# A change to a kernel

A Trainium2 kernel in raw Bass. Each change is traced through the code before it is run; then its result is given, and at the end why.

## The inputs

From the reference program:

~~~python
D_MODEL = 1024
BATCH = 1
SEQ = 2048
DEPTH = 1
D_MIX = D_MODEL
D_POOL = D_MIX // 2
D_SGU = D_MIX - D_POOL
POOL_WINDOWS = (2, 4, 8, 16)
N_POOL_GROUPS = len(POOL_WINDOWS)
POOL_GROUP = D_POOL // N_POOL_GROUPS
N_SGU_HEADS = 4
SGU_HEAD = D_SGU // N_SGU_HEADS
CHUNK = 128
SPLITS = (D_POOL, 2 * D_POOL, 2 * D_POOL + D_SGU, 2 * D_POOL + 2 * D_SGU)
D_IN_PROJ = 2 * D_POOL + 3 * D_SGU
DEEPNORM_ALPHA = (2.0 * DEPTH) ** 0.25
DEEPNORM_BETA = (8.0 * DEPTH) ** -0.25
LN_EPS = 1e-5
kernel_name = "hybrid_pool_sgu_deepnorm_adaln"
_drawn_inputs = setup_inputs
def setup_inputs(seed: int = 0) -> dict:
    key = jax.random.key(seed)
    ks = jax.random.split(key, 16)
    f32 = jnp.float32
    x = jax.random.normal(ks[0], (BATCH, SEQ, D_MODEL), f32)
    c = jax.random.normal(ks[1], (BATCH, D_MODEL), f32)
    w_ada = jax.random.normal(ks[2], (DEPTH, D_MODEL, 3 * D_MODEL), f32) * (0.5 * D_MODEL ** -0.5)
    b_ada = jax.random.normal(ks[3], (DEPTH, 3 * D_MODEL), f32) * 0.02
    w_in = jax.random.normal(ks[4], (DEPTH, D_MODEL, D_IN_PROJ), f32) * D_MODEL ** -0.5
    w_pool = jax.random.normal(ks[5], (DEPTH, N_POOL_GROUPS, POOL_GROUP, POOL_GROUP), f32) * POOL_GROUP ** -0.5
    pool_scale = 1.0 + 0.1 * jax.random.normal(ks[6], (DEPTH, D_POOL), f32)
    sgu_ln_g = 1.0 + 0.1 * jax.random.normal(ks[7], (DEPTH, N_SGU_HEADS, SGU_HEAD), f32)
    sgu_ln_b = 0.02 * jax.random.normal(ks[8], (DEPTH, N_SGU_HEADS, SGU_HEAD), f32)
    w_sgu = jax.random.normal(ks[9], (DEPTH, N_SGU_HEADS, CHUNK, CHUNK), f32) * CHUNK ** -0.5
    b_sgu = 1.0 + 0.1 * jax.random.normal(ks[10], (DEPTH, N_SGU_HEADS, CHUNK), f32)
    w_out = jax.random.normal(ks[11], (DEPTH, D_MIX, D_MODEL), f32) * (D_MIX ** -0.5 * DEEPNORM_BETA)
    ln_g = 1.0 + 0.1 * jax.random.normal(ks[12], (DEPTH, D_MODEL), f32)
    ln_b = 0.02 * jax.random.normal(ks[13], (DEPTH, D_MODEL), f32)
    return {"x": x, "c": c, "w_ada": w_ada, "b_ada": b_ada, "w_in": w_in,
            "w_pool": w_pool, "pool_scale": pool_scale, "sgu_ln_g": sgu_ln_g,
            "sgu_ln_b": sgu_ln_b, "w_sgu": w_sgu, "b_sgu": b_sgu, "w_out": w_out,
            "ln_g": ln_g, "ln_b": ln_b}
def setup_inputs(seed=0):
    import zlib
    import numpy as np
    out = dict(_drawn_inputs(seed))
    spreads = {}
    factors = {'b_ada': 8.0,
     'pool_scale': 8.0,
     'sgu_ln_g': 8.0,
     'sgu_ln_b': 64.0,
     'b_sgu': 8.0,
     'ln_b': 2.772}
    for name, (base, spread) in spreads.items():
        noise = np.random.default_rng([zlib.crc32(name.encode()), seed]).standard_normal(out[name].shape)
        drawn = base * np.exp(spread * noise) if base else spread * noise
        out[name] = __import__('jax').numpy.asarray(drawn.astype(out[name].dtype))
    for name, factor in factors.items():
        out[name] = (out[name] * factor).astype(out[name].dtype)
    return out
~~~

## The kernel

This version passes the check below. Parts that the changes do not touch are left out, as marked.

~~~python
from contextlib import ExitStack
import concourse.bass as bass
from concourse import mybir
ALU = mybir.AluOpType
ACT = mybir.ActivationFunctionType
F32 = mybir.dt.float32
F32R = mybir.dt.float32r
P = 128
T = 512
TILES = T // P
G = 4
WINDOWS = (2, 4, 8, 16)
HALO = 16
EPS = 1e-5
V_UNITS = 4
IN_UNITS = V_UNITS + 4 * G
OUT_UNITS = 8
UNITS = IN_UNITS + OUT_UNITS
FAST = (1, 2)
PRODUCTS = 7
FAST_UNITS = IN_UNITS + 2 * PRODUCTS
PARTS = ((0, 0, 0, 0), (0, 1, 1, 0), (1, 2, 2, 0), (1, 3, 3, 0), (2, 4, 0, 0), (2, 5, 1, 0), (3, 6, 2, 1), (3, 7, 3, 1),
# ... lines 23 to 28 stand in the diff
MOD_COLS = 16
SGU_AFTER = (8, 10, 14, 17)
# ... lines 31 to 35 left out
EARLY = (0, 4, 5, 6, 1, 2, 3, 7)
EARLY_CHANNEL = (4, 5, 6)
EARLY_LANDING = {0: 2, 4: 0, 5: 1, 6: 3, 1: 2, 2: 0, 3: 1, 7: 3}
FIRST_LOOP = 8
XA_UNITS = tuple(V_UNITS + 4 * g for g in range(G))
FOLD_AFTER = {6: 1, 8: 2, 10: 3}
XA_ALONE = (12, 16)
# ... lines 43 to 47 left out
QUARTER = 256
# ... lines 49 to 63 left out
class Steps:
    def __init__(self, sem, per_chunk):
        self.sem, self.per_chunk, self.n = sem, per_chunk, per_chunk
    def begin(self, chunk):
        assert self.n == self.per_chunk
        self.chunk, self.n = chunk, 0
    def then(self, eng, instruction):
        self.n += 1
        instruction.then_inc(self.sem, 1)
        eng.wait_ge(self.sem, self.chunk * self.per_chunk + self.n)
def hybrid_layer(nc, x, x_channels, w_units, mod_units, vectors, b_gate, ln_g, ln_b, b_sgu, w_pool, w_sgu, out):
    D = x.shape[1]
    KT = D // P
    HALF = D // 2
# ... lines 78 to 84 left out
    out_units = nc.dram_tensor("out_units", [PRODUCTS, 2, P, D], F32).ap()
    xa_units = nc.dram_tensor("xa_units", [G, P, D], F32).ap()
    with ExitStack() as ctx:
        def sb(name, shape, dt=F32):
            return ctx.enter_context(nc.sbuf_tensor(name, shape, dt))
        def sem(name):
            return ctx.enter_context(nc.semaphore(name))
        hH, hL = sb("h_high", [P, KT, T], F32R), sb("h_low", [P, KT, T], F32R)
        yH, yL = sb("y_high", [P, KT, T], F32R), sb("y_low", [P, KT, T], F32R)
        wF = sb("w_float", [P, F_SLOTS, 1024])
        wH, wL = sb("w_high", [P, S_SLOTS, 1024], F32R), sb("w_low", [P, S_SLOTS, 1024], F32R)
        xn = sb("x_norm", [P, TILES, D])
        z = sb("z", [P, TILES, D])
        lngB, lnbB, gateB = sb("ln_g_rows", [P, D]), sb("ln_b_rows", [P, D]), sb("gate_rows", [P, D])
        gv = sb("v_gelu", [P, TILES, T])
        wS, mS = sb("w_spare", [P, 1024]), sb("mod_spare", [P, 2, 1024])
        meanB, rstdB = sb("x_mean_rows", [P, T])[:, :], sb("x_rstd_rows", [P, T])[:, :]
        wt = sb("w_sgu_turned", [P, G * P])
        wpF = sb("w_pool", [P, G * P])
# ... lines 104 to 112 left out
        mixed = sb("mixed", [P, T])
# ... lines 114 to 130 left out
        aH, aL = sb("ys_high", [P, G, T // 2], F32R), sb("ys_low", [P, G, T // 2], F32R)
        macc = gv
        lastH, lastL = [t[:, :, :].rearrange("p k t -> p (k t)").rearrange("p (s n) -> p s n", n=1024)
                        for t in (hH, hL)]
        lst = sb("last_stats", [P, 4, 6])
# ... lines 136 to 147 stand in the diff
        z_stored = [sem(f"z_stored{j}") for j in range(TILES)]
        vec_landed, small_landed, rows_landed = sem("vec_landed"), sem("small_landed"), sem("rows_landed")
        wsgu_landed, bgate_landed = sem("wsgu_landed"), sem("b_gate_landed")
        const_ready, ident_zero, mask_ready = sem("const_ready"), sem("ident_zero"), sem("mask_ready")
        x_rstd, v_rstd, z_rstd = sem("x_rstd_ready"), sem("v_rstd_ready"), sem("z_rstd_ready")
# ... lines 153 to 159 stand in the diff
        mod_multiplied, mod_used = sem("mod_unit_used_by_tensor"), sem("mod_unit_used_by_vector")
# ... lines 161 to 166 left out
        xa_landed = [sem(f"xa_landed{i}") for i in range(len(XA_ALONE))]
        xa_stored, pool_landed = sem("xa_stored"), sem("w_pool_landed")
        gate_summed, gate_ready = sem("gate_summed"), sem("gate_ready")
# ... lines 170 to 181 left out
        sgu_done = sem("sgu_product_done")
        yp_ready, yp_high, yp_low = sem("yp_ready"), sem("yp_high_ready"), sem("yp_low_ready")
        ys_summed, ys_mixed, ys_ready = sem("sgu_summed"), sem("sgu_mixed"), sem("ys_ready")
# ... lines 185 to 191 stand in the diff
        part_read = sem("product_added_to_z")
# ... lines 193 to 195 left out
        pool_steps = Steps(sem("pool_steps"), sum(range(2, 2 + G)))
        v_steps, x_steps = Steps(sem("v_steps"), 2 * TILES), Steps(sem("x_steps"), 2 * TILES)
        z_steps = [Steps(sem("z_first_half_steps"), TILES), Steps(sem("z_second_half_steps"), 4 * TILES)]
        def wait(eng, s, value):
            if not isinstance(value, int) or value > 0:
                eng.wait_ge(s, value)
# ... lines 202 to 204 left out
        def units(c):
            return FAST_UNITS if c in FAST else UNITS
        def base(c):
            return sum(units(i) for i in range(c))
        def own(c, n):
            return (c, n) if n < units(c) else (c + 1, n - units(c))
        def low_loaded(c, n):
            return c > 0 and n < IN_UNITS
        def lows(c, n):
            return n + 1 if c == 0 else UNITS + sum(units(i) - IN_UNITS for i in range(1, c)) + n - IN_UNITS + 1
        def low_loads(c, n):
            before = sum(1 for i in range(1, c) for u in range(IN_UNITS) if (base(i) + u) % S_SLOTS == (base(c) + n) % S_SLOTS)
            return before + n // S_SLOTS + 1
        def classic(c):
            return sum(1 for i in range(c) if i not in FAST)
# ... lines 220 to 225 left out
        def early_w(unit):
            if unit < V_UNITS:
                return tuple(t[:, 2 * unit:2 * unit + 2, :].rearrange("p a b -> p (a b)") for t in (yH, yL))
# ... lines 229 to 243 stand in the diff
            return (B[:, 0, :], B[:, 1, :]) if g == 0 else (A[:, 0, :], A[:, 1, :])
        def mod_column(k):
            return k + 1 if k < SINGLE else 3 + k // 2
        def w_of(c, n):
            if c == 0 and n in EARLY:
                return early_w(n)
            return wH[:, (base(c) + n) % S_SLOTS, :], wL[:, (base(c) + n) % S_SLOTS, :]
# ... lines 251 to 259 stand in the diff
            return X_STATS_IN, X_ROWS_IN, X_CENTRE_IN, H_IN
# ... lines 261 to 265 left out
        def m_wait(eng, m):
            nth = sum(1 for i in range(m + 1) if m_sem(i) == m_sem(m))
            eng.wait_ge(m_landed[m_sem(m)], nth * 16)
        block = ctx.enter_context(nc.Block())
        @block.sync
# ... lines 271 to 284 stand in the diff
                    if c == FAST[0] and n == IN_UNITS:
                        sp.wait_ge(out_stored, G * PRODUCTS * 16)
                    source = out_units[(n - IN_UNITS) // 2, (n - IN_UNITS) % 2]
                elif n in XA_UNITS and not first:
# ... lines 289 to 315 stand in the diff
            def load_m(m):
                before = m - M_SLOTS
                if before in PE_MODS:
                    sp.wait_ge(mod_multiplied, PE_MODS.index(before) + 1)
                elif before >= 0:
                    sp.wait_ge(mod_used, DVE_MODS.index(before) + 1)
                sp.dma_start(m_slot(m), mod_units[m]).then_inc(m_landed[m_sem(m)], 16)
            sp.dma_start(vec_rows[:, :], vectors).then_inc(vec_landed, 16)
            def load_early(unit):
                i = EARLY_LANDING[unit]
                held = [u for u in EARLY[:EARLY.index(unit)] if EARLY_LANDING[u] == i]
                if held:
                    sp.wait_ge(w_low, EARLY.index(held[-1]) + 1)
                sp.dma_start(early_float(unit), w_units[unit]).then_inc(early_landed[i], 16)
# ... lines 330 to 354 left out
            sp.dma_start(bsguB[:, :], b_sgu.broadcast_to([P, G * P])).then_inc(small_landed, 16)
# ... lines 356 to 361 left out
            sp.wait_ge(w_low, len(EARLY))
            sp.dma_start(bgate_row, b_gate).then_inc(bgate_landed, 16)
            def chunk(c, first, last):
                _, x_rows_in, _, _ = x_tables(c)
                for n in range(V_UNITS if first else 0, units(c)):
                    if first and n == V_UNITS + 2:
                        sp.wait_ge(gate_added, GATE_UNITS)
                        for i, unit in enumerate(XA_ALONE):
                            sp.dma_start(w_float(c, unit), w_units[unit]).then_inc(xa_landed[i], 16)
# ... lines 371 to 378 stand in the diff
                    if first and n in (12, 13):
# ... lines 380 to 391 stand in the diff
                    if first and n == 14:
                        sp.wait_ge(gate_added, 6)
                        sp.dma_start(lngB[:, :], ln_g.broadcast_to([P, D])).then_inc(rows_landed, 16)
                        sp.dma_start(lnbB[:, :], ln_b.broadcast_to([P, D])).then_inc(rows_landed, 16)
                    if not first and 2 <= n < 2 + TILES:
                        j = n - 2
                        sp.wait_ge(z_ready, (c - 1) * TILES + j + 1)
                        sp.dma_start(out_tiles[c - 1, j], z[:, j, :]).then_inc(z_stored[j], 16)
# ... lines 400 to 403 left out
                    if not last and n == x_rows_in:
# ... lines 405 to 407 left out
                            .then_inc(rows_stored, 16)
# ... lines 409 to 415 stand in the diff
                        sp.wait_ge(rows_stored, (c + 1) * 32)
                        for r, rows in enumerate((meanB, rstdB)):
                            sp.dma_start(rows, token_rows[r:r + 1, :].broadcast_to([P, T]))\
                                .then_inc(token_rows_landed, 16)
                    if 17 <= n < 17 + TILES:
                        j = n - 17
                        if first:
                            sp.wait_ge(gate_added, GATE_UNITS + 1)
# ... lines 424 to 429 stand in the diff
                sp.wait_ge(z_ready, (CHUNKS - 1) * TILES + j + 1)
                sp.dma_start(out_tiles[CHUNKS - 1, j], z[:, j, :]).then_inc(z_stored[j], 16)
            for half in range(2):
                cut = slice(half * HALF, (half + 1) * HALF)
                sp.wait_ge(tail_halves, half + 1)
                sp.dma_start(out_tiles[CHUNKS - 1, TILES - 1][:, cut], z[:, TILES - 1, cut])\
                    .then_inc(z_stored[TILES - 1], 16)
            for j in range(TILES):
                sp.wait_ge(z_stored[j], (CHUNKS + (j == TILES - 1)) * 16)
        @block.gpsimd
        def _(pool):
# ... lines 441 to 449 left out
            def x_rstds(c, j):
                pool.wait_ge(x_stats, c * TILES + j + 1)
                rstd(x_rstd, xve[:, j:j + 1], xrs[:, j:j + 1], minus_half[:, 0:1])
            pool.wait_ge(const_ready, 4)
            for j in range(TILES):
                x_rstds(0, j)
                if j < TILES - 1:
                    pool.wait_ge(x_rstd, j + 1)
                    nc.gpsimd.tensor_scalar(xoff[:, j:j + 1], xmv[:, j, 0:1], xrs[:, j:j + 1], -1.0,
                                            ALU.mult, ALU.mult).then_inc(x_offset, 1)
# ... lines 460 to 463 left out
            nc.gpsimd.affine_select(out=ws, in_=ws, compare_op=ALU.is_ge, fill=0.0, base=0,
                                    pattern=[[0, G], [-1, P]], channel_multiplier=1).then_inc(mask_ready, 1)
# ... lines 466 to 504 stand in the diff
                        z_rstds(c - 1, j)
# ... lines 506 to 524 stand in the diff
        @block.scalar
        def _(act):
            def early_high(unit):
                i = EARLY_LANDING[unit]
                nth = sum(1 for u in EARLY[:EARLY.index(unit) + 1] if EARLY_LANDING[u] == i)
                act.wait_ge(early_landed[i], nth * 16)
                nc.scalar.activation(early_w(unit)[0], early_float(unit), ACT.Copy).then_inc(w_high, 1)
            def split_high(c, n):
                c, n = own(c, n)
                wait(act, unit_done, base(c) + n - S_SLOTS + 1)
# ... lines 535 to 545 stand in the diff
            def h_evacuate(c, k):
                shift, scale = modc[:, k // 2, k % 2:k % 2 + 1], modc[:, k // 2, 2 + k % 2:3 + k % 2]
                if c == 0:
                    act.wait_ge(x_turned, k + 1)
                    act.wait_ge(mod_ready, mod_column(k))
                    wait(act, h_low, k - 1)
# ... lines 552 to 554 left out
                else:
                    act.wait_ge(xT_ready, (c - 1) * KT + k + 1)
                    act.wait_ge(unit_done, base(c - 1) + IN_UNITS)
# ... lines 558 to 569 left out
            def fold_copy(g):
                act.wait_ge(folded, g + 1)
                for half, bank in enumerate(fold_banks(g)):
                    done = nc.scalar.activation(xa_float(g)[:, half * T:(half + 1) * T], bank, ACT.Copy)
# ... lines 574 to 596 left out
            act.wait_ge(unit_done, V_UNITS)
            for j in range(TILES):
                nc.scalar.activation(gv[:, j, :], A[:, j, :], ACT.Gelu).then_inc(v_gelu, 1)
            act.wait_ge(unit_done, V_UNITS + 1)
# ... lines 601 to 603 left out
            act.wait_ge(unit_done, V_UNITS + 2)
            nc.scalar.activation(tanh[:, :], B[:, 1, :], ACT.Tanh, scale=0.5).then_inc(ga_tanh, 1)
            act.wait_ge(unit_done, V_UNITS + 3)
            nc.scalar.activation(ug[:, :], B[:, 2, :], ACT.Gelu).then_inc(u_gelu, 1)
            split_high(0, FIRST_LOOP + 1)
            act.wait_ge(yp_ready, 1)
            nc.scalar.activation(yH[:, 0, :], yP[:, :], ACT.Copy).then_inc(yp_high, 1)
            def chunk(c, first, last):
                sgu_after, mix_in, ys_in = places(first)
                _, _, _, h_in = x_tables(c)
                for n in range(FIRST_LOOP if first else 0, IN_UNITS + 1 if last else units(c)):
                    if not (last and n in LAST_SPLITS_IN):
                        split_high(c, n + AHEAD)
# ... lines 617 to 623 stand in the diff
                        fold_copy(FOLD_AFTER[n - 1])
                    g, step = (n - V_UNITS - 1) // 4, (n - V_UNITS - 1) % 4
                    if n > V_UNITS and g < G:
                        act.wait_ge(unit_done, base(c) + n)
                        if step == 0:
                            wait(act, pooled, c * G + g)
                            nc.scalar.activation(X[:, HALO:], B[:, 0, :], ACT.Copy).then_inc(xa_copied, 1)
                        if step == 1:
                            wait(act, gb_gated, c * G + g)
# ... lines 633 to 635 left out
                        if step == 2:
                            wait(act, ys_mixed, c * G + g)
# ... lines 638 to 641 left out
                    for g in range(G):
                        if n == V_UNITS + 4 * g + 3:
                            act.wait_ge(yp_ready, c * G + g + 1)
# ... lines 645 to 676 left out
        def _(dve):
# ... lines 678 to 714 left out
            def mod_sum(m):
# ... lines 716 to 722 left out
                for a in range(1024 // wide):
                    rows, c_col = m_slot(m)[:, a * wide:(a + 1) * wide], csilu[:, first_col + a:first_col + a + 1]
# ... lines 725 to 789 left out
            def gate_sum(k):
                m_wait(dve, MOD_COLS + k)
                rows = m_slot(MOD_COLS + k)
# ... lines 793 to 820 left out
            def pooling(c, g, first):
# ... lines 822 to 838 left out
                mean = vec.scalar_tensor_tensor(out=dst[:, HALO:], in0=src[:, HALO:], scalar=1.0 / w,
                                                in1=X[:, HALO:], op0=ALU.mult, op1=ALU.subtract)
                if first:
                    head = slice(HALO, HALO + w - 1)
                    setup.then(dve, mean)
                    setup.then(dve, vec.tensor_tensor(dst[:, head], src[:, head], count_inv[:, 0:w - 1], ALU.mult))
                    mean = vec.tensor_tensor(dst[:, head], dst[:, head], X[:, head], ALU.subtract)
                mean.then_inc(pooled, 1)
            def gate(tanh_ready, gated, out_t, bank, value):
                dve.wait_ge(tanh_ready, value)
                vec.scalar_tensor_tensor(out=out_t[:, :], in0=tanh[:, :], scalar=1.0, in1=B[:, bank, :],
                                         op0=ALU.add, op1=ALU.mult).then_inc(gated, 1)
            def y_pool(c, g):
# ... lines 852 to 868 stand in the diff
                summed = mixed[:, :].rearrange("p (j t) -> p j t", j=TILES)
                bank = A[:, 2 + g % 2, :].rearrange("p (j t) -> p j t", j=TILES)
                addend = E[:, g:g + 1, :].broadcast_to([P, TILES, P])
                vec.scalar_tensor_tensor(out=summed, in0=bank, scalar=scale, in1=addend,
                                         op0=ALU.mult, op1=ALU.add).then_inc(ys_summed, 1)
            def mix(c, g):
                dve.wait_ge(ys_summed, c * G + g + 1)
                dve.wait_ge(u_gelu, c * G + g + 1)
# ... lines 877 to 884 stand in the diff
                vec.tensor_tensor(yL[:, row, :], src[:, :], yH[:, row, :].bitcast(F32), ALU.subtract).then_inc(low, 1)
# ... lines 886 to 891 stand in the diff
                for p, (product, bank, j, half) in enumerate(PARTS):
                    if product != i:
                        continue
                    cut = slice(half * HALF, (half + 1) * HALF)
                    psum = (A, B)[bank // 4][:, bank % 4, :]
                    earlier = [o for o in range(p) if PARTS[o][2:] == (j, half)]
                    if earlier:
                        dve.wait_ge(part_read, nth + earlier[0] + 1)
                        ins = vec.tensor_tensor(z[:, j, cut], psum, z[:, j, cut], ALU.add)
                    else:
                        dve.wait_ge(z_landed[j], (c + 1) * 16)
                        ins = vec.scalar_tensor_tensor(out=z[:, j, cut], in0=z[:, j, cut], scalar=ALPHA, in1=psum,
                                                       op0=ALU.mult, op1=ALU.add)
                    ins.then_inc(part_read, 1)
            def z_stats_of(c, j):
                last_part = max(p for p in range(len(PARTS)) if PARTS[p][2] == j)
                dve.wait_ge(part_read, FAST.index(c) * len(PARTS) + last_part + 1)
# ... lines 909 to 911 left out
                vec.tensor_scalar(zve[:, j:j + 1], zmv[:, j, 1:2], EPS, None, ALU.add).then_inc(z_stats, 1)
# ... lines 913 to 924 left out
            def z_half(c, j, half, bank, nth):
# ... lines 926 to 928 left out
                product = vec.tensor_tensor(tanh[:, :], bank[:, j, :], gateB[:, cut], ALU.mult)
# ... lines 930 to 960 left out
            def chunk(c, first, last):
# ... lines 962 to 971 left out
                sgu_after, mix_in, ys_in = places(first)
# ... lines 973 to 975 left out
                for n in range(FIRST_LOOP if first else 0, IN_UNITS + 1 if last else units(c)):
# ... lines 977 to 997 left out
                    if n > V_UNITS and g < G:
# ... lines 999 to 1003 left out
                        if step == 3:
                            wait(dve, ys_ready, c * G + g)
                            gate(gb_tanh, gb_gated, sgb, 3, c * G + g + 1)
                    for g in range(G):
# ... lines 1008 to 1011 left out
                        if n == ys_in[g]:
                            dve.wait_ge(ys_mixed, c * G + g + 1)
                            dve.wait_ge(gb_gated, c * G + g + 1)
# ... lines 1015 to 1020 stand in the diff
                        gate_bias()
                    if last and n in LAST_SPLITS_IN:
                        for unit in LAST_SPLITS_IN[n]:
                            if unit < IN_UNITS + 4:
                                split_low(c, unit)
                            else:
                                i = unit - IN_UNITS - 4
                                dve.wait_ge(last_high, i + 1)
                                vec.tensor_tensor(lastL[:, i, :], xn[:, i, :], lastH[:, i, :].bitcast(F32),
                                                  ALU.subtract).then_inc(last_low, 1)
                    if n == V_UNITS + 1:
# ... lines 1032 to 1041 left out
                    if not last and n in h_in:
                        for k in h_in[n]:
# ... lines 1044 to 1049 stand in the diff
                            if first:
                                dve.wait_ge(gate_ready, 2)
                                dve.wait_ge(rows_landed, 32)
                            dve.wait_ge(unit_done, base(c) + IN_UNITS + 4)
                        z_half(c, j, 0, A, j)
            run_chunks(chunk)
            z_steps[1].begin(classic(CHUNKS - 1))
            tail_steps.begin(0)
            for nth, (j, half) in enumerate(LAST_DONE[:-3]):
                dve.wait_ge(last_done, nth + 1)
                z_half(CHUNKS - 1, j, half, (A, B)[half], nth)
# ... lines 1061 to 1064 left out
            for nth in range(len(LAST_DONE) - 3, len(LAST_DONE)):
                piece = nth - (len(LAST_DONE) - 3)
                lo, hi = ((0, HALF), (HALF, HALF + QUARTER), (HALF + QUARTER, D))[piece]
                dve.wait_ge(last_done, nth + 1)
# ... lines 1069 to 1085 left out
        def _(pe):
# ... lines 1087 to 1092 left out
            def token_unit(w, q, tiles, banks, actH, actL, j_order=range(TILES), parts=(0, 1), passes=(0, 1, 2)):
                for j in j_order:
                    cut = slice(j * P, (j + 1) * P)
                    for a in parts:
                        k, row = tiles[a], slice(a * T, (a + 1) * T)
# ... lines 1098 to 1287 left out
            def last_block(j, half, i, bank, lo=0, hi=T):
# ... lines 1289 to 1291 left out
                for a, k in enumerate((i, G + i)):
                    row = slice(a * T + lo, a * T + hi)
                    done = product(bank, yH[:, k, cut], yL[:, k, cut], high[:, row], low[:, row],
                                   start=(i == 0 and a == 0), stop=(i == 3 and a == 1))
                return done
            def last_products(c):
                pe.wait_ge(yp_ready, (c + 1) * G)
                pe.wait_ge(ys_summed, (c + 1) * G)
                for j, half, parts in LAST_ORDER:
# ... lines 1301 to 1303 left out
                    for i in parts:
# ... lines 1305 to 1310 left out
                        done = last_block(j, half, i, (A, B)[half][:, j, :])
# ... lines 1312 to 1314 left out
                for lo, bank in ((0, B[:, TILES - 1, 0:QUARTER]), (QUARTER, A[:, 0, 0:QUARTER])):
                    for i in range(4):
                        done = last_block(TILES - 1, 1, i, bank, lo, lo + QUARTER)
                    done.then_inc(last_done, 1)
            def fast_unit(c, w, i, r):
                nth = FAST.index(c)
# ... lines 1321 to 1330 left out
                for qq in range(2):
# ... lines 1332 to 1342 left out
                    for t in range(2):
                        psum = (A, B)[bank0 // 4][:, bank0 % 4 + t, :]
                        cut = slice(col + t * P, col + (t + 1) * P)
                        done = product(psum, high[:, at, cut], low[:, at, cut], w[0][:, block], w[1][:, block],
# ... lines 1347 to 1408 left out
def kernel(x, c, w_ada, b_ada, w_in, w_pool, pool_scale, sgu_ln_g, sgu_ln_b, w_sgu, b_sgu, w_out, ln_g, ln_b):
# ... lines 1410 to 1414 left out
    kt, half = d // P, d // 2
# ... lines 1416 to 1420 left out
    units = [by_rows(wi[2 * q:2 * q + 2, :, col_v:col_v + T]) for q in range(V_UNITS)]
# ... lines 1422 to 1428 left out
    for k in range(SINGLE):
        one = wa[:, :, 0:2, k * P:(k + 1) * P].reshape(kt, P, 2 * P)
# ... lines 1431 to 1459 left out
~~~

## The check

Each version is built for the chip and then run in the instruction-level simulator with its race detector on. The run must end, and the outputs must be finite and agree with the reference within bounds. A version can fail by a data race, a semaphore race, a deadlock, NaN or inf, wrong values, a read of memory that it has not written, or a refusal by the build. The simulator fills memory that was never written with NaN and refuses most reads of bytes that still belong to an earlier tile.

## Change 1, to the kernel above

~~~diff
--- before.py
+++ after.py
@@ -23,6 +23,10 @@
          (4, 4, 0, 1), (4, 5, 1, 1), (5, 6, 0, 1), (5, 7, 1, 1), (6, 4, 2, 1), (6, 4, 2, 0), (6, 5, 3, 1), (6, 5, 3, 0))
 READ_IN = {IN_UNITS + 3 + 2 * i: i for i in range(PRODUCTS - 1)}
 LATE_IN = {25: 0, 26: 1, 27: 2, 28: 3}
+PREP_LOAD_IN = {(0, 18): 0, (0, 19): 1, (0, 27): 2, (1, 6): 3}
+GATE_IN = {(0, 23): 0, (0, 26): 1, (1, 2): 2, (1, 8): 3}
+SUMS_IN = {(0, 24): 0, (0, 27): 1, (1, 4): 2, (1, 9): 3}
+PREP_STORE_IN = {(0, 25): 0, (1, 1): 1, (1, 6): 2, (1, 11): 3}
 F_SLOTS = 2
 S_SLOTS = 4
 AHEAD = 2
@@ -136,12 +140,11 @@
         xT = xn.rearrange("p j d -> p (j d)").rearrange("p (k t) -> p k t", t=T)
         bsguB, wsN = mixed, yP
         s12, s34 = wS[:, 0:T], mS[:, :, :].rearrange("p a (b n) -> p (a b) n", b=2)
-        t12, t4 = wS, wpF
         bgate_row = wS[0:1, :]
         A = ctx.enter_context(nc.psum_tensor("bank_a", [P, 4, T], F32))
         B = ctx.enter_context(nc.psum_tensor("bank_b", [P, 4, T], F32))
-        w_landed = [sem(f"w_landed{i}") for i in range(F_SLOTS)]
-        early_landed = w_landed + [sem("w_landed_gate_rows"), sem("w_landed_spare")]
+        w_landed = [sem(f"w_landed{i}") for i in range(2 * F_SLOTS)]
+        early_landed = w_landed[:F_SLOTS] + [sem("w_landed_gate_rows"), sem("w_landed_spare")]
         m_landed = [sem(f"m_landed{i}") for i in range(M_SLOTS)]
         xn_landed = [sem(f"xn_landed{j}") for j in range(TILES)]
         z_landed = [sem(f"z_landed{j}") for j in range(TILES)]
@@ -153,7 +156,7 @@
         w_high, w_low = sem("w_high_ready"), sem("w_low_ready")
         unit_done = sem("unit_done")
         low_stored = [sem(f"w_low_stored{i}") for i in range(S_SLOTS)]
-        v_low_stored = sem("v_w_low_stored")
+        v_low_stored, v0_low_stored = sem("v_w_low_stored"), sem("v0_w_low_stored")
         low_landed = [sem(f"w_low_landed{i}") for i in range(S_SLOTS)]
         vec_turned, vec_ready = sem("vec_turned"), sem("vec_ready")
         c_tanh, c_ready = sem("c_tanh_ready"), sem("c_ready")
@@ -185,7 +188,7 @@
         ys_high, ys_low = sem("ys_high_ready"), sem("ys_low_ready")
         z_added, z_stats, z_ready = sem("z_added"), sem("z_stats_ready"), sem("z_ready")
         last_landed = [sem(f"last_w_landed{i}") for i in range(4)]
-        prep_landed = [[sem(f"prep{b}_landed{h}") for h in range(2)] for b in range(2)]
+        prep_landed = [sem(f"prep_landed{h}") for h in range(2)]
         prep_steps, prep_ready, out_stored = Steps(sem("prep_steps"), 3), sem("prep_ready"), sem("out_units_stored")
         s_steps, s12_ready, s34_ready = sem("s1_ready"), sem("s12_ready"), sem("s34_ready")
         s34_high, s34_low = sem("s34_high_ready"), sem("s34_low_ready")
@@ -229,15 +232,26 @@
             return wH[:, unit % S_SLOTS, :], wL[:, unit % S_SLOTS, :]
         def early_float(unit):
             return (wF[:, 0, :], wF[:, 1, :], gateB[:, :], wS[:, :])[EARLY_LANDING[unit]]
+        def landing(c, n):
+            if c == 0 and n in XA_ALONE:
+                return None
+            if c in FAST and n >= IN_UNITS and (n - IN_UNITS) % 4 >= 2:
+                return F_SLOTS + n % F_SLOTS
+            return n % F_SLOTS
+        def loaded(slot, c, n):
+            return [(i, u) for i in range(c + 1) for u in range(len(EARLY) if i == 0 else 0, units(i))
+                    if (i, u) <= (c, n) and landing(i, u) == slot]
         def landed_at(c, n):
-            early = sum(1 for u in EARLY if EARLY_LANDING[u] == n % F_SLOTS) - len(EARLY) // F_SLOTS
-            first = c == 0
-            early -= sum(1 for u in XA_ALONE if u % F_SLOTS == n % F_SLOTS and not (first and n < u))
-            return ((base(c) + n) // F_SLOTS + 1 + early) * 16
+            slot = landing(c, n)
+            early = sum(1 for u in EARLY if EARLY_LANDING[u] == slot) if slot < F_SLOTS else 0
+            return (len(loaded(slot, c, n)) + early) * 16
         def w_float(c, n):
             if c == 0 and n in XA_ALONE:
                 return mS[:, XA_ALONE.index(n), :]
-            return wF[:, n % F_SLOTS, :]
+            slot = landing(c, n)
+            if slot < F_SLOTS:
+                return wF[:, slot, :]
+            return gv[:, 2 * (slot - F_SLOTS):2 * (slot - F_SLOTS) + 2, :].rearrange("p j t -> p (j t)")
         def xa_float(g):
             return w_float(0, XA_UNITS[g])
         def fold_banks(g):
@@ -251,9 +265,13 @@
         def y_float(c, g):
             return wpF[:, :] if c in FAST and g % 2 else yP[:, :]
         def prep_tile(q, half):
-            if q % 2 == 0:
+            if q in (0, 2):
                 return mS[:, half, :]
-            return gv[:, 2 * half:2 * half + 2, :].rearrange("p j t -> p (j t)")
+            if q == 1:
+                return gv[:, 2 * half:2 * half + 2, :].rearrange("p j t -> p (j t)")
+            return z[:, half, :]
+        def prep_sums(q):
+            return (wS[:, :], wpF[:, :]) if q < G - 1 else (z[:, 2, :], z[:, 3, 0:T])
         def x_tables(c):
             if c in FAST:
                 return FAST_X_STATS_IN, FAST_X_ROWS_IN, FAST_X_CENTRE_IN, FAST_H_IN
@@ -271,14 +289,19 @@
         def _(sp):
             def load_w(c, n):
                 c, n = own(c, n)
-                held_c, held = (c, n - F_SLOTS) if n >= F_SLOTS or c == 0 else (c - 1, units(c - 1) + n - F_SLOTS)
-                if low_loaded(held_c, held):
-                    sp.wait_ge(w_high, base(held_c) + held + 1)
-                else:
-                    wait(sp, w_low, lows(held_c, held))
                 first = c == 0
                 if first and n in XA_ALONE:
                     return
+                slot = landing(c, n)
+                held = loaded(slot, c, n)[:-1]
+                if slot >= F_SLOTS:
+                    sp.wait_ge(sgu_done, (c + 1) * G)
+                if held and low_loaded(*held[-1]):
+                    sp.wait_ge(w_high, base(held[-1][0]) + held[-1][1] + 1)
+                elif held:
+                    sp.wait_ge(w_low, lows(*held[-1]))
+                else:
+                    sp.wait_ge(w_low, len(EARLY))
                 if first and n == XA_UNITS[1] + F_SLOTS:
                     sp.wait_ge(xa_stored, 32)
                 if c in FAST and n >= IN_UNITS:
@@ -289,27 +312,30 @@
                     source = xa_units[XA_UNITS.index(n)]
                 else:
                     source = w_units[n]
-                sp.dma_start(wF[:, n % F_SLOTS, :], source).then_inc(w_landed[n % F_SLOTS], 16)
+                sp.dma_start(w_float(c, n), source).then_inc(w_landed[slot], 16)
             def store_xa(g):
                 sp.wait_ge(fold_copied, g + 1)
                 sp.dma_start(xa_units[g], xa_float(g)).then_inc(xa_stored, 16)
             def store_low(n):
                 sp.wait_ge(w_low, max(n + 1, len(EARLY)))
-                stored = v_low_stored if n < V_UNITS else low_stored[n % S_SLOTS]
+                stored = low_stored[n % S_SLOTS] if n >= V_UNITS else v_low_stored if n else v0_low_stored
                 sp.dma_start(low_units[n], w_of(0, n)[1].bitcast(F32)).then_inc(stored, 16)
             def prep_load(q):
                 if q == 0:
                     sp.wait_ge(w_low, XA_ALONE[-1] + 1)
-                elif q == 1:
+                if q == 1:
                     sp.wait_ge(sgu_done, G)
-                else:
-                    sp.wait_ge(out_stored, (q - 1) * PRODUCTS * 16)
+                if q == 2:
+                    sp.wait_ge(out_stored, PRODUCTS * 16)
+                if q == G - 1:
+                    for j in range(TILES):
+                        sp.wait_ge(z_stored[j], 16)
                 for half in range(2):
-                    sp.dma_start(prep_tile(q, half), w_units[IN_UNITS + half * G + q]).then_inc(prep_landed[q % 2][half], 16)
+                    sp.dma_start(prep_tile(q, half), w_units[IN_UNITS + half * G + q]).then_inc(prep_landed[half], 16)
             def prep_store(q):
                 sp.wait_ge(prep_ready, q + 1)
-                zero, one = prep_tile(q, 0), prep_tile(q, 1)
-                for i, half_unit in enumerate((zero[:, 0:T], t4[:, :], zero[:, T:], t12[:, 0:T], t12[:, T:], one[:, 0:T],
+                zero, one, (t12, t4) = prep_tile(q, 0), prep_tile(q, 1), prep_sums(q)
+                for i, half_unit in enumerate((zero[:, 0:T], t4, zero[:, T:], t12[:, 0:T], t12[:, T:], one[:, 0:T],
                                                one[:, T:])):
                     cut = slice(q % 2 * T, (q % 2 + 1) * T)
                     sp.dma_start(out_units[i, q // 2][:, cut], half_unit).then_inc(out_stored, 16)
@@ -371,8 +397,8 @@
                         store_xa(1)
                     if n + 2 * AHEAD < IN_UNITS + 4 or not last:
                         load_w(c, n + 2 * AHEAD)
-                    if first and V_UNITS < n < FIRST_LOOP:
-                        for unit in ((4, 5, 6, 7), (0, 1), (2, 3))[n - V_UNITS - 1]:
+                    if first and n in (5, 9, 10):
+                        for unit in {5: (4, 5, 6, 7, 0), 9: (1,), 10: (2, 3)}[n]:
                             store_low(unit)
                     if first and FIRST_LOOP <= n + AHEAD < IN_UNITS:
                         store_low(n + AHEAD)
@@ -380,12 +406,10 @@
                         store_xa(n - 10)
                     if first and n == UNITS - 1:
                         sp.wait_ge(xa_stored, G * 16)
-                    if first and n in (18, 19, 24, 26):
-                        prep_load((18, 19, 24, 26).index(n))
-                    if first and n in (23, 25, 27):
-                        prep_store((23, 25, 27).index(n))
-                    if c == 1 and n == 1:
-                        prep_store(G - 1)
+                    if (c, n) in PREP_STORE_IN:
+                        prep_store(PREP_STORE_IN[c, n])
+                    if (c, n) in PREP_LOAD_IN:
+                        prep_load(PREP_LOAD_IN[c, n])
                     if last and 6 <= n < 6 + 4:
                         sp.wait_ge(h_high, CHUNKS * KT)
                         sp.dma_start(xn[:, n - 6, :], w_units[IN_UNITS + 4 + n - 6]).then_inc(last_landed[n - 6], 16)
@@ -409,7 +433,8 @@
                         sp.dma_start(token_rows[1].rearrange("(j p) -> p j", p=P), xrs[:, :],
                                      allow_slow_non_contiguous=True)\
                             .then_inc(rows_stored, 16)
-                        for i in range(TILES):
+                    if not last and x_rows_in <= n < x_rows_in + TILES:
+                        for i in (n - x_rows_in,) if c in FAST else (range(TILES) if n == x_rows_in else ()):
                             sp.dma_start(xT[:, 2 * i:2 * i + 2, :], x_channels[c + 1][:, 2 * i:2 * i + 2, :])\
                                 .then_inc(xT_landed[i], 16)
                     if not last and n == x_rows_in + 1:
@@ -424,6 +449,8 @@
                             sp.wait_ge(gate_summed, 2)
                         else:
                             sp.wait_ge(z_stored[j], c * 16)
+                            if c == FAST[0]:
+                                sp.wait_ge(out_stored, G * PRODUCTS * 16)
                         sp.dma_start(z[:, j, :], x_tiles[c, j]).then_inc(z_landed[j], 16)
             run_chunks(chunk)
             for j in range(TILES - 1):
@@ -466,39 +493,6 @@
             def z_rstds(c, j):
                 pool.wait_ge(z_stats, c * TILES + j + 1)
                 rstd(z_rstd, zve[:, j:j + 1], zrs[:, j:j + 1], minus_half[:, 0:1])
-            def prepare_out_units():
-                gp = nc.gpsimd
-                pool.wait_ge(gate_ready, 2)
-                for q in range(G):
-                    prep_steps.begin(q)
-                    zero, one = prep_tile(q, 0), prep_tile(q, 1)
-                    for half, t in enumerate((zero, one)):
-                        rows = t.rearrange("p (b n) -> p b n", b=2)
-                        gate = gateB[:, half * HALF:(half + 1) * HALF].rearrange("p (o n) -> p o n", o=1)
-                        pool.wait_ge(prep_landed[q % 2][half], (q // 2 + 1) * 16)
-                        done = gp.tensor_tensor(rows, rows, gate.broadcast_to([P, 2, T]), ALU.mult)
-                    prep_steps.then(pool, done)
-                    b21, b11, b22, b12 = zero[:, 0:T], zero[:, T:], one[:, 0:T], one[:, T:]
-                    wait(pool, out_stored, q * PRODUCTS * 16)
-                    prep_steps.then(pool, gp.tensor_tensor(t12[:, 0:T], b12, b11, ALU.subtract))
-                    prep_steps.then(pool, gp.tensor_tensor(t12[:, T:], b22, t12[:, 0:T], ALU.subtract))
-                    gp.tensor_tensor(t4[:, :], b21, t12[:, T:], ALU.subtract)
-                    gp.tensor_tensor(b12, b22, b12, ALU.subtract).then_inc(prep_ready, 1)
-            def sums_of_y(c, g):
-                gp, nth, half = nc.gpsimd, FAST.index(c) * G + g, T // 2
-                if nth == 0:
-                    pool.wait_ge(out_stored, G * PRODUCTS * 16)
-                pool.wait_ge(ys_ready, c * G + g + 1)
-                pool.wait_ge(yp_ready, c * G + g + 1)
-                pool.wait_ge(ys_low, c * G + g)
-                a12, a22 = y_float(c, g)[:, 0:half], y_float(c, g)[:, half:]
-                a11, a21 = mixed[:, 0:half], mixed[:, half:]
-                gp.tensor_tensor(s12[:, 0:half], a21, a22, ALU.add).then_inc(s_steps, 1)
-                pool.wait_ge(s_steps, nth + 1)
-                gp.tensor_tensor(s12[:, half:], s12[:, 0:half], a11, ALU.subtract).then_inc(s12_ready, 1)
-                gp.tensor_tensor(s34[:, g, 0:half], a11, a21, ALU.subtract)
-                pool.wait_ge(s12_ready, nth + 1)
-                gp.tensor_tensor(s34[:, g, half:], a12, s12[:, half:], ALU.subtract).then_inc(s34_ready, 1)
             def chunk(c, first, last):
                 if not first:
                     for j in range(TILES):
@@ -506,19 +500,9 @@
                 for j in range(TILES):
                     pool.wait_ge(v_stats, c * TILES + j + 1)
                     rstd(v_rstd, vve[:, j, :], vrs[:, j, :], minus_half[:, :])
-                if c in FAST:
-                    x_rstds(c + 1, 0)
-                    x_rstds(c + 1, 1)
-                    sums_of_y(c, 0)
-                    x_rstds(c + 1, 2)
-                    x_rstds(c + 1, 3)
-                    for g in range(1, G):
-                        sums_of_y(c, g)
-                elif not last:
+                if not last:
                     for j in range(TILES):
                         x_rstds(c + 1, j)
-                if first:
-                    prepare_out_units()
             run_chunks(chunk)
             for j in range(TILES):
                 z_rstds(CHUNKS - 1, j)
@@ -535,11 +519,12 @@
                 if c == 0 and n in XA_ALONE:
                     act.wait_ge(fold_copied, XA_UNITS.index(n) + 1)
                 else:
-                    act.wait_ge(w_landed[n % F_SLOTS], landed_at(c, n))
+                    act.wait_ge(w_landed[landing(c, n)], landed_at(c, n))
                 if low_loaded(c, n):
                     if c == 1 and n < S_SLOTS:
                         act.wait_ge(low_stored[n], (IN_UNITS // S_SLOTS - 1) * 16)
-                        act.wait_ge(v_low_stored, V_UNITS * 16)
+                        act.wait_ge(v0_low_stored, 16)
+                        act.wait_ge(v_low_stored, (V_UNITS - 1) * 16)
                     nc.scalar.dma_start(w_of(c, n)[1].bitcast(F32), low_units[n])\
                         .then_inc(low_landed[(base(c) + n) % S_SLOTS], 16)
                 nc.scalar.activation(w_of(c, n)[0], w_float(c, n), ACT.Copy).then_inc(w_high, 1)
@@ -617,7 +602,7 @@
                     if n == V_UNITS:
                         act.wait_ge(unit_done, base(c) + V_UNITS)
                         if c == FAST[0]:
-                            act.wait_ge(out_stored, G * PRODUCTS * 16)
+                            act.wait_ge(out_stored, 2 * PRODUCTS * 16)
                         for j in range(TILES):
                             nc.scalar.activation(gv[:, j, :], A[:, j, :], ACT.Gelu).then_inc(v_gelu, 1)
                     if first and n - 1 in FOLD_AFTER:
@@ -852,17 +837,13 @@
                 dve.wait_ge(pooled, c * G + g + 1)
                 wait(dve, yp_low, c * G + g)
                 dve.wait_ge(ga_gated, c * G + g + 1)
-                if c in FAST and g >= 2:
-                    dve.wait_ge(s34_ready, FAST.index(c) * G + g - 1)
                 if c == FAST[0] and g == 1:
-                    dve.wait_ge(out_stored, G * PRODUCTS * 16)
+                    dve.wait_ge(out_stored, (G - 1) * PRODUCTS * 16)
                 vec.scalar_tensor_tensor(out=y_float(c, g), in0=S[(g + 1) % 2][:, HALO:], scalar=halfc[:, g:g + 1],
                                          in1=sga[:, :], op0=ALU.mult, op1=ALU.mult).then_inc(yp_ready, 1)
             def sgu_sum(c, g, first):
                 dve.wait_ge(sgu_done, c * G + g + 1)
                 wait(dve, ys_low, c * G + g)
-                done = sum(1 for i in FAST if i < c) * G + (g if c in FAST else 0)
-                wait(dve, s34_ready, done)
                 if first and g == 0:
                     dve.wait_ge(e_ready, 1)
                 scale = halfc[:, G + g:G + g + 1]
@@ -877,8 +858,10 @@
                 vec.tensor_tensor(mixed[:, :], mixed[:, :], ug[:, :], ALU.mult).then_inc(ys_mixed, 1)
             def y_low(c, g, high, low, row, src):
                 dve.wait_ge(high, c * G + g + 1)
-                if c == 0 and g == 0:
-                    dve.wait_ge(v_low_stored, V_UNITS * 16)
+                if c == 0 and g == 0 and row == 0:
+                    dve.wait_ge(v0_low_stored, 16)
+                elif c == 0 and row > 1:
+                    dve.wait_ge(v_low_stored, (V_UNITS - 1) * 16)
                 if c in FAST and src is mixed:
                     vec.tensor_tensor(aL[:, g, :], mixed[:, 0:T // 2], aH[:, g, :].bitcast(F32), ALU.subtract)
                     src = s12
@@ -886,6 +869,37 @@
             def late_low(c, g):
                 dve.wait_ge(s34_high, FAST.index(c) * G + g + 1)
                 vec.tensor_tensor(yL[:, g, :], s34[:, g, :], yH[:, g, :].bitcast(F32), ALU.subtract).then_inc(s34_low, 1)
+            def gate_weights(q):
+                dve.wait_ge(gate_ready, 2)
+                prep_steps.begin(q)
+                for half in range(2):
+                    rows = prep_tile(q, half).rearrange("p (b n) -> p b n", b=2)
+                    gate = gateB[:, half * HALF:(half + 1) * HALF].rearrange("p (o n) -> p o n", o=1)
+                    dve.wait_ge(prep_landed[half], (q + 1) * 16)
+                    done = vec.tensor_tensor(rows, rows, gate.broadcast_to([P, 2, T]), ALU.mult)
+                prep_steps.then(dve, done)
+            def sum_weights(q):
+                zero, one, (t12, t4) = prep_tile(q, 0), prep_tile(q, 1), prep_sums(q)
+                b21, b11, b22, b12 = zero[:, 0:T], zero[:, T:], one[:, 0:T], one[:, T:]
+                if 0 < q < G - 1:
+                    dve.wait_ge(out_stored, q * PRODUCTS * 16)
+                prep_steps.then(dve, vec.tensor_tensor(t12[:, 0:T], b12, b11, ALU.subtract))
+                prep_steps.then(dve, vec.tensor_tensor(t12[:, T:], b22, t12[:, 0:T], ALU.subtract))
+                vec.tensor_tensor(t4, b21, t12[:, T:], ALU.subtract)
+                vec.tensor_tensor(b12, b22, b12, ALU.subtract).then_inc(prep_ready, 1)
+            def sums_of_y(c, g):
+                nth, half = FAST.index(c) * G + g, T // 2
+                if nth == 0:
+                    dve.wait_ge(out_stored, (G - 1) * PRODUCTS * 16)
+                dve.wait_ge(ys_ready, c * G + g + 1)
+                a12, a22 = y_float(c, g)[:, 0:half], y_float(c, g)[:, half:]
+                a11, a21 = mixed[:, 0:half], mixed[:, half:]
+                vec.tensor_tensor(s12[:, 0:half], a21, a22, ALU.add).then_inc(s_steps, 1)
+                vec.tensor_tensor(s34[:, g, 0:half], a11, a21, ALU.subtract)
+                dve.wait_ge(s_steps, nth + 1)
+                vec.tensor_tensor(s12[:, half:], s12[:, 0:half], a11, ALU.subtract).then_inc(s12_ready, 1)
+                dve.wait_ge(s12_ready, nth + 1)
+                vec.tensor_tensor(s34[:, g, half:], a12, s12[:, half:], ALU.subtract).then_inc(s34_ready, 1)
             def add_parts(c, i):
                 nth = FAST.index(c) * len(PARTS)
                 dve.wait_ge(unit_done, base(c) + IN_UNITS + 2 * i + 2)
@@ -1015,6 +1029,8 @@
                             vec.tensor_tensor(mixed[:, :], mixed[:, :], sgb[:, :], ALU.mult).then_inc(ys_ready, 1)
                         if n == V_UNITS + 4 * g + 3:
                             y_low(c, g, yp_high, yp_low, g, y_float(c, g))
+                        if n == ys_in[g] and c in FAST:
+                            sums_of_y(c, g)
                         if n == ys_in[g]:
                             y_low(c, g, ys_high, ys_low, G + g, mixed)
                     if first and n == GATE_BIAS_IN:
@@ -1044,6 +1060,10 @@
                             h_split(c + 1, k)
                     if c in FAST and n in LATE_IN:
                         late_low(c, LATE_IN[n])
+                    if (c, n) in GATE_IN:
+                        gate_weights(GATE_IN[c, n])
+                    if (c, n) in SUMS_IN:
+                        sum_weights(SUMS_IN[c, n])
                     if c not in FAST and n >= IN_UNITS + 4:
                         j = n - IN_UNITS - 4
                         if j == 0:
~~~

### Trace

1. The hunks in order.
 - Schedule tables `PREP_LOAD_IN`, `GATE_IN`, `SUMS_IN`, `PREP_STORE_IN` are added.
 - `t12, t4` move into `prep_sums`. `w_landed` grows from 2 to 4 semaphores, and `early_landed` keeps the first two.
 - `v0_low_stored` is split from `v_low_stored`.
 - `prep_landed` shrinks from a 2x2 grid (parity, half) to one semaphore per half.
 - `landing`, `loaded`, `landed_at`, `w_float` let some FAST units land in `gv`.
 - `prep_tile(3)` and `prep_sums(3)` use `z`.
 - SP: `load_w`, `store_low`, `prep_load`, `prep_store`, the low-store timing, the spread `xT` loads, and an `out_stored` wait before the `z` loads of chunk 1.
 - GpSimd loses `prepare_out_units` and `sums_of_y`. VectorE gains `gate_weights`, `sum_weights`, `sums_of_y`, and two `s34_ready` waits go.
 - ScalarE: the landing index, the low-store waits, and `out_stored` lowered to 2 * 7 * 16.

2. Landing counts. In chunk 0 unit 8 has slot 0. `loaded(0, 0, 8)` has one entry, and `EARLY_LANDING` has two units on 0 (4 and 2), so the wait is 48. Unit 10 gives 64. Units 12 and 16 return None. Unit 14 follows unit 10 in slot 0, so its load waits `w_low` 11. Each slot load waits for the split of its previous holder, so at most one load per semaphore is in flight. This closes.

3. `gv` as weight slots. `IN_UNITS` = 4 + 16 = 20. In a FAST chunk units 22, 26, 30 go to slot 2 and 23, 27, 31 to slot 3. Does a load overwrite v? `sp.wait_ge(sgu_done, (c + 1) * G)` puts it after all SGU products of the chunk. Does the next Gelu overwrite weights? It waits `unit_done, base(c) + V_UNITS`, which comes after every product of the previous chunk and so after their splits. The last `prep_tile(1)` store also reads `gv`, and the ScalarE wait for 224 covers groups 0 and 1. Group 2 stores need `prep_ready` 3, behind VectorE's wait for 224, so they cannot fill that count. This closes.

4. Low stores. Unit 0 occupies rows 0 and 1 of `yL`. The first `y_low` waits `v0_low_stored` 16, and row 1 comes later on the same engine. Rows above 1 wait for 48, the total of units 1, 2, 3. Both counts are full totals of their semaphores. This closes.

5. `prep_steps`. The order is gate 0 at (0,23), sum 0 at (0,24), gate 1 at (0,26), sum 1 at (0,27), gate 2 at (1,2), sum 2 at (1,4), gate 3 at (1,8), sum 3 at (1,9). Each group makes 1 + 2 = 3 steps, so `begin` finds n = 3. The dependent subtracts have waits between them. The final write of `b12` follows reads of it whose step has been waited for. All operands are SBUF F32, legal on VectorE. This closes.

6. `prep_landed`. The loads now do `.then_inc(prep_landed[half], 16)` for every q. SP issues q = 0 at n = 18 and q = 1 at n = 19. The VectorE wait is `dve.wait_ge(prep_landed[half], (q + 1) * 16)`, first reached at n = 23 for 16. Is the q = 1 load held until q = 0 has landed or that wait has passed?
 - `prep_load(1)` waits only `sgu_done >= 4`, which TensorE raises for the SGU products.
 - The `load_w(0, 23)` before it waits for the holder of its slot, unit 21: `w_low` 22. The printed `z` branch at n = 19 waits `gate_added` or `gate_summed`. None of these follows from the q = 0 weights landing.
 - The sole printed waits on `prep_landed` are in `gate_weights`. VectorE at n = 23 is later than its split of unit 21, which precedes that unit's use. SP at n = 19 therefore does not depend on VectorE's n = 23.
 So both transfers may be in flight, four DMAs on two semaphores.

7. Can queue order rescue it? q = 0 and q = 1 of one half go out on the same SP queue. The Trainium skill's DMA page says a copy's 16 engines finish independently and each adds 1, and that two DMAs in flight sharing one semaphore let a wait pass early on the later one's increments. For half 0, 12 increments of q = 0 and 4 of q = 1 make 16 while part of `mS[:, 0, :]` has not landed. Before the change q = 0 used `prep_landed[0][half]` and q = 1 `prep_landed[1][half]`, so parity kept these apart. The suspicion stands: the wait for 16 can be met by different increments.

8. Does it recur for q = 2? `prep_load(2)` at SP (0,27) waits `out_stored` 112, which proves only that group 0 is stored. `prep_store(1)`, which would prove gate 1 passed, is at (1,1). No printed line there puts the q = 2 increments after VectorE's wait for 32. That is a second exposure of the same kind. For q = 3, `prep_store(2)` precedes the load at (1,6), and its `prep_ready` 3 follows gate 2. That one is ordered.

9. `out_stored` at 336. Sum 3 has no `out_stored` wait, so group 3's stores could mix into the count unless VectorE waits 336 before (1,9) or those stores are otherwise held behind its wait for 336. `sums_of_y(1, 0)` waits 336 before (1,9) if `ys_in[0]` is at most 9. `places` is left out, so this stays undecided.

10. `z` as scratch. `prep_load(3)` waits all `z_stored[j]` at 16, and the chunk 0 stores precede it at n = 2 to 5. Writes to `z[:, 2:4]` follow `prep_landed` of q = 3. The chunk 1 reloads wait for 448, all stores. `s12` and `s34` now have VectorE as both writer and low reader, with `s12_ready` and `s34_ready` still incremented for other engines. The removed `s34_ready` waits guarded GpSimd reads of `mixed` and `y_float`, which are now VectorE reads. Overwrites come later in the same queue, behind VectorE's waits on `ys_low` and `yp_low`, which cover those reads.

11. Is there a cycle? SP at (0,25) needs sum 0 from VectorE n = 24, whose splits reach unit 26, loaded by SP at n = 22. SP at (1,1) needs sum 1 from (0,27), before which VectorE's splits reach unit 27, loaded at SP (0,23). SP (1,6) needs sum 2 at (1,4), and SP (1,11) needs sum 3 at (1,9). None closes a loop.

12. Weighing. The merged `prep_landed` is unordered on every schedule, because the q = 0 and q = 1 loads are issued one SP step apart without a landing wait between. It is met at VectorE's chunk 0 n = 23, ahead of the q = 2 exposure and the undecided `out_stored` case. The resulting early read would also be a data race, but the ambiguous wait comes first. The expected failure is a semaphore race.

Verdict before the run: it fails with a semaphore race (chance of passing: 8 in 100).

### Result

The version passed the check. It also gave the right result on a Trainium2 chip.

## Why change 1 passed

A near version deadlocked:

~~~text
DeadlockException: Deadlock detected!
simulate(): machine quiescent with 19 timeline(s) still parked — deadlock:
  core 0 I-148: parked on SemWait { wait: SyncWait { sync_type: semaphore, id: 138, ant_name: Some("w_low_ready"), wait_mode: sem_ge_imm, wait_value: Some(11), wait_reg: None }, receive_overhead_ns: 0 }
  core 0 I-1954: parked on SemWait { wait: SyncWait { sync_type: semaphore, id: 144, ant_name: Some("v_w_low_stored"), wait_mode: sem_ge_imm, wait_value: Some(64), wait_reg: None }, receive_overhead_ns: 7 }
[cut]
~~~

From that version to this one:

~~~diff
--- before.py
+++ after.py
@@ -157,5 +157,5 @@
         unit_done = sem("unit_done")
         low_stored = [sem(f"w_low_stored{i}") for i in range(S_SLOTS)]
-        v_low_stored = sem("v_w_low_stored")
+        v_low_stored, v0_low_stored = sem("v_w_low_stored"), sem("v0_w_low_stored")
         low_landed = [sem(f"w_low_landed{i}") for i in range(S_SLOTS)]
         vec_turned, vec_ready = sem("vec_turned"), sem("vec_ready")
@@ -319,5 +319,5 @@
             def store_low(n):
                 sp.wait_ge(w_low, max(n + 1, len(EARLY)))
-                stored = v_low_stored if n < V_UNITS else low_stored[n % S_SLOTS]
+                stored = low_stored[n % S_SLOTS] if n >= V_UNITS else v_low_stored if n else v0_low_stored
                 sp.dma_start(low_units[n], w_of(0, n)[1].bitcast(F32)).then_inc(stored, 16)
             def prep_load(q):
@@ -399,5 +399,5 @@
                         load_w(c, n + 2 * AHEAD)
                     if first and n in (5, 9, 10):
-                        for unit in {5: (4, 5, 6, 7), 9: (0, 1), 10: (2, 3)}[n]:
+                        for unit in {5: (4, 5, 6, 7, 0), 9: (1,), 10: (2, 3)}[n]:
                             store_low(unit)
                     if first and FIRST_LOOP <= n + AHEAD < IN_UNITS:
@@ -524,5 +524,6 @@
                     if c == 1 and n < S_SLOTS:
                         act.wait_ge(low_stored[n], (IN_UNITS // S_SLOTS - 1) * 16)
-                        act.wait_ge(v_low_stored, V_UNITS * 16)
+                        act.wait_ge(v0_low_stored, 16)
+                        act.wait_ge(v_low_stored, (V_UNITS - 1) * 16)
                     nc.scalar.dma_start(w_of(c, n)[1].bitcast(F32), low_units[n])\
                         .then_inc(low_landed[(base(c) + n) % S_SLOTS], 16)
@@ -858,6 +859,8 @@
             def y_low(c, g, high, low, row, src):
                 dve.wait_ge(high, c * G + g + 1)
-                if c == 0 and g == 0:
-                    dve.wait_ge(v_low_stored, V_UNITS * 16)
+                if c == 0 and g == 0 and row == 0:
+                    dve.wait_ge(v0_low_stored, 16)
+                elif c == 0 and row > 1:
+                    dve.wait_ge(v_low_stored, (V_UNITS - 1) * 16)
                 if c in FAST and src is mixed:
                     vec.tensor_tensor(aL[:, g, :], mixed[:, 0:T // 2], aH[:, g, :].bitcast(F32), ALU.subtract)
~~~

The version could most easily have hung in the low halves of the v units, which sit in `yL` until stored. Unit 0 fills rows 0 and 1, and the first pool `y_low` overwrites row 0.

In the near version, SP stored units 0 and 1 at n = 9 and units 2 and 3 at n = 10. Every store increments `v_low_stored`, and `y_low` waited for all four: 64. At n = 8, before those stores, SP runs `store_low(10)`, whose `sp.wait_ge(w_low, max(n + 1, len(EARLY)))` asks for 11. That matches I-148. I-1954 is the VectorE wait in `y_low`: the only other wait for 64 on that semaphore is ScalarE's for chunk 1, which cannot be reached while `w_low` is short of 11. VectorE is in order, so the split of unit 10 sits behind it. Each waits for the other.

Here `5: (4, 5, 6, 7, 0)` stores unit 0 before n = 8, needing only `w_low` 8. `dve.wait_ge(v0_low_stored, 16)` is all that row 0 asks. Row 1 is covered by the same store. Rows above 1 wait for 48, the full total of units 1 to 3. The deadlock rule follows from the code's queue order and the message.

The merged `prep_landed` also passed, in the simulator and separately on the chip.

The trace in hindsight. Step 6 quoted `.then_inc(prep_landed[half], 16)` and rightly showed that two loads can be in flight. Step 7 went wrong, and steps 8 and 12 repeated its error: it assumed that VectorE's wait for 16 can be reached while they are.

SP loads unit 24 at n = 20, after both prep loads, and ScalarE waits for its full count. With `AHEAD = 2`, VectorE has likely split it before gate 0 at (0,23). The Trainium skill's DMA page says that a semaphore increment lands only after every earlier write from that SDMA engine. All 16 increments of a later 128-partition load therefore imply that q = 0 and q = 1 have landed. The same load covers gate 1's wait for 32: q = 0 and q = 1 have then given all 32, and SP issues q = 2 only at (0,27), after group 0 is stored. Step 8's second exposure was therefore none. Step 12's "unordered on every schedule" was false. Why the detector stayed silent is not shown.

Step 4 checked totals and row order but not what the stores wait behind, and step 11 never visited these stores. Comparing `store_low(10)` at n = 8 with the stores at n = 9 and 10 would have shown where the risk lay.

To carry over. When stores that free a buffer are delayed, check that the overwriter's wait needs none that the issuing queue places behind a wait which that same engine satisfies only after its own wait. Before calling a shared DMA semaphore ambiguous, check whether a full 16-engine completion of a later load on the same queue is already required before its wait.
